# A change to a kernel

A Trainium2 kernel in raw Bass. Each change is traced through the code before it is run; then its result is given, and at the end why.

## The inputs

From the reference program:

~~~python
D_MODEL = 2048
BATCH = 1
SEQ = 256
DEPTH = 1
CHUNK = 64
EPS = 1e-5
SSD_EXPAND = 2
SSD_D_INNER = SSD_EXPAND * D_MODEL
SSD_HEAD_DIM = 64
SSD_HEADS = SSD_D_INNER // SSD_HEAD_DIM
SSD_GROUPS = 8
SSD_HEADS_PER_GROUP = SSD_HEADS // SSD_GROUPS
SSD_STATE = 128
SSD_CONV = 4
SSD_CONV_DIM = SSD_D_INNER + 2 * SSD_GROUPS * SSD_STATE
MLA_HEADS = 16
MLA_Q_RANK = 512
MLA_KV_RANK = 512
MLA_NOPE = 128
MLA_ROPE = 64
MLA_V = 128
MLA_QK = MLA_NOPE + MLA_ROPE
ROPE_THETA = 10000.0
Q_BLOCK = 128
N_BRANCH = 2
PEER_HEADS = 8
PEER_N_KEYS = 128
PEER_EXPERTS = PEER_N_KEYS * PEER_N_KEYS
PEER_TOPK = 16
PEER_D_KEY = 256
PEER_HALF = PEER_D_KEY // 2
PEER_TOKEN_BLOCK = 128
DEEPNORM_ALPHA = (2 * DEPTH) ** 0.25
DEEPNORM_BETA = (8 * DEPTH) ** -0.25
IN_WIDTHS = (SSD_D_INNER, SSD_CONV_DIM, SSD_HEADS, MLA_Q_RANK, MLA_KV_RANK, MLA_ROPE, N_BRANCH * D_MODEL)
IN_DIM = sum(IN_WIDTHS)
IN_OFFSETS = tuple(int(v) for v in np.cumsum(IN_WIDTHS)[:-1])
~~~

The reference program's inputs, by name, type and shape:

~~~text
x: float32 [1, 256, 2048]
c: float32 [1, 2048]
positions: int32 [1, 256]
w_ada: float32 [1, 2048, 12288]
b_ada: float32 [1, 12288]
w_in: float32 [1, 2048, 15488]
b_gate: float32 [1, 4096]
conv_w: float32 [1, 4, 6144]
conv_b: float32 [1, 6144]
dt_bias: float32 [1, 64]
A_log: float32 [1, 64]
D_skip: float32 [1, 64]
ssd_norm_w: float32 [1, 4096]
w_ssd_out: float32 [1, 4096, 2048]
q_norm_w: float32 [1, 512]
w_uq: float32 [1, 512, 3072]
kv_norm_w: float32 [1, 512]
w_ukv: float32 [1, 512, 4096]
w_mla_out: float32 [1, 2048, 2048]
w_mix_out: float32 [1, 2048, 2048]
ln1_g: float32 [1, 2048]
ln1_b: float32 [1, 2048]
peer_w_q: float32 [1, 2048, 2048]
peer_keys_1: float32 [1, 128, 128]
peer_keys_2: float32 [1, 128, 128]
peer_u: float32 [1, 16384, 2048]
peer_v: float32 [1, 16384, 2048]
ln2_g: float32 [1, 2048]
ln2_b: float32 [1, 2048]
~~~

## The kernel

This version passes the check below. Parts that the changes do not touch are left out, as marked.

~~~python
import math
from contextlib import ExitStack
import numpy as np
import concourse.bass as bass
from concourse import mybir
F32 = mybir.dt.float32
F32R = mybir.dt.float32r
U32 = mybir.dt.uint32
I32 = mybir.dt.int32
ALU = mybir.AluOpType
ACT = mybir.ActivationFunctionType
AX_X = mybir.AxisListType.X
ds = bass.ds
P = 128
D = 2048
SEQ = 256
BLK = SEQ // P
DC = D // P
EPS = 1e-5
SSD_IN = 2 * D
# ... lines 21 to 24 left out
CONV_DIM = SSD_IN + 2 * GROUPS * P
# ... lines 26 to 29 left out
NOPE, ROPE, MV = 128, 64, 128
PEER_HEADS, KEYS, TOPK = 8, 128, 16
ALPHA = 2 ** 0.25
SCALE = (NOPE + ROPE) ** -0.5
W = 512
# ... lines 35 to 37 left out
COL_X = SSD_IN
COL_B = COL_X + SSD_IN
COL_C = COL_B + GROUPS * P
COL_DT = SSD_IN + CONV_DIM
# ... lines 42 to 45 left out
COL_END = COL_G + 2 * D
S_Z, S_X, S_LOW, S_G = 0, 8, 16, 18
# ... lines 48 to 53 stand in the diff
PC_NW, PC_CB, PC_BG, PC_ADA = COLS_T1 + 96, COLS_T2, COLS_T2 + 48, COLS_T2 + 80
COLS_ALL = 360
# ... lines 56 to 62 left out
U_WQ, N_WQ = 202, 8
U_END = 218
# ... lines 65 to 71 stand in the diff
    c[:, C_ST:C_ST + P] = r[:, None] > r[None, :]
    c[:, C_ONE:C_ONE + P] = 1.0
    c[0, C_MK + 192:C_MK + 256] = -1e30
    c[0, C_MQ:C_MQ + 64] = 1.0
# ... lines 76 to 81 stand in the diff
        self.eng, self.sem, self.n, self.trips = eng, sem, 0, 0
    def step(self, ins):
        self.n += 1
        ins.then_inc(self.sem, 1)
    def wait(self, but=0):
        self.eng.wait_ge(self.sem, self.trips + self.n - but)
    def link(self, ins):
        self.step(ins)
        self.wait()
    def enter(self, i, per, first=0):
        self.trips, self.per, self.at = i * per - first * per, per, self.n
# ... lines 93 to 95 left out
def build(nc, a, out, stop="all"):
    ctx = ExitStack()
    with ctx:
        KB = 1024
        def at(name, offset, shape, dt=F32):
            return nc.alloc_sbuf_tensor_at(name, shape, dt, offset=SBUF_START + int(offset))
        small = [160]
        def sm(name, shape, dt=F32):
# ... lines 104 to 107 left out
        def sem(name):
            return ctx.enter_context(nc.semaphore(name))
        con = sm("con", [P, C_ALL])
# ... lines 111 to 120 left out
        cos2 = sm("cos2", [P, BLK, ROPE])
        sin2 = sm("sin2", [P, BLK, ROPE])
        keysT = sm("keysT", [P, 2, KEYS])
        st = sm("st", [P, 64])
        acc = sm("acc", [P, 2, W])
        bn = acc[:, 1, 0:48].rearrange("p (b k n) -> p b k n", k=4, n=6)
        ident = con[:, C_ID:C_ID + P]
        upper = con[:, C_UP:C_UP + P]
        strict = con[:, C_ST:C_ST + P]
        raw = at("raw", 14 * KB, [P, 4, 4, W])
        whi = at("whi", 46 * KB, [P, 2, 4, W], F32R)
        wlo = at("wlo", 62 * KB, [P, 2, 4, W], F32R)
# ... lines 133 to 139 stand in the diff
        xnT = at("xnT", 142 * KB, [P, DC, SEQ])
        oT = at("oT", 126 * KB, [P, DC, SEQ])
# ... lines 142 to 199 left out
        gtmp = at("gtmp", 190 * KB, [P, W])
        x1 = at("x1", 158 * KB, [P, BLK, D])
        ln1 = at("ln1", 174 * KB, [P, 2, D])
# ... lines 203 to 209 stand in the diff
        scur = at("scur", 94 * KB, [P, 2, KEYS])
        swork = at("swork", 95 * KB, [P, 2, KEYS])
        cand = at("cand", 96 * KB, [P, TOPK, TOPK])
        cwork = at("cwork", 97 * KB, [P, TOPK * TOPK])
        onehot = at("onehot", 98 * KB, [P, TOPK, TOPK])
        pk = lambda name, k, shape, dt=F32: at(name, 99 * KB + 128 * k, shape, dt)
        sval = pk("sval", 0, [P, 2, TOPK])
        sidx = pk("sidx", 1, [P, 2, TOPK], U32)
        sidf = pk("sidf", 2, [P, 2, TOPK])
# ... lines 219 to 236 stand in the diff
        psf = ps[:, :, :, :].rearrange("p a b n -> p (a b n)")
        raw_full = [sem(f"raw_full{j}") for j in range(4)]
        hi_ready = sem("hi_ready")
        lo_ready = sem("lo_ready")
        pe_used = sem("pe_used")
        params_in = sem("params_in")
        x_loaded = sem("x_loaded")
        ada_full = [sem(f"ada_full{j}") for j in range(ADA_BUFS)]
        con_in = sem("con_in")
# ... lines 246 to 251 left out
        ada2_full = [sem(f"ada2_full{j}") for j in range(4)]
        ada2_used = sem("ada2_used")
        ada3_full = [sem(f"ada3_full{j}") for j in range(2)]
# ... lines 255 to 258 left out
        ada_in_ready = sem("ada_in_ready")
# ... lines 260 to 332 left out
        h2_ready = sem("h2_ready")
# ... lines 334 to 336 left out
        qT_a = sem("qT_a")
        qT_v = sem("qT_v")
# ... lines 339 to 348 stand in the diff
        gelu_ready = sem("gelu_ready")
        row_full = [sem(f"row_full{j}") for j in range(ROWS)]
        row_used = sem("row_used")
# ... lines 352 to 356 left out
        fin_ready = sem("fin_ready")
        out_done = sem("out_done")
        held = sem("held")
        dve_step = sem("dve_step")
        act_step = sem("act_step")
        pool_step = sem("pool_step")
        probe_done = sem("probe_done")
# ... lines 364 to 369 stand in the diff
            return order.index(phase) <= upto
        last_unit = {"setup": U_LOW, "low": U_ATT, "att": U_MLA, "mla": U_SSD, "ssd": U_G0, "g0": U_SO,
# ... lines 372 to 382 stand in the diff
            def load(base, j, i, per, src):
                n = base + j
                sp_.wait_ge(lo_ready, i * per + (n + 1))
                sp_.sem_inc(held, 1)
                kcs, width = src.shape[1:]
                dst = raw[:, n % 4, :, 0:width] if kcs == 4 else \
# ... lines 389 to 395 stand in the diff
                    q0, j0 = divmod(n - ADA_BUFS, 8)
                    if j0 < ADA_V:
                        sp_.wait_ge(ada_used, q0 * ADA_V + j0 + 1)
                    else:
                        sp_.wait_ge(ada_pe_used, q0 * (8 - ADA_V) + j0 - ADA_V + 1)
                sp_.dma_start(ada1_in(n), a["p_ada1"][ds(n * P, P), :]).then_inc(ada_full[n % ADA_BUFS], 16)
# ... lines 402 to 448 left out
            if on("wq"):
                with sp_.Fori(0, 2) as i:
                    for u in range(8):
                        load(U_WQ, u, i, N_WQ, unit("p_pq", i * 8 + u))
            if not on("wq"):
# ... lines 454 to 462 stand in the diff
            mm = nc.tensor.matmul
            def wait_unit(base, j, i, per):
                pe.wait_ge(lo_ready, i * per + (base + j + 5))
            def token_unit(base, j, i, per, x_hi, x_lo, k0, klast, outs, width=W, kcs=4, used=True):
                wait_unit(base, j, i, per)
# ... lines 468 to 481 left out
            def channel_unit(base, j, i, per, x_hi, x_lo, k0, klast, tiles, kcs=4, used=True, width=P):
# ... lines 483 to 488 left out
                for kc in range(kcs):
                    k = k0 + kc
                    for o, c, first in tiles:
                        wh, wl = hi[:, kc, c:c + width], lo[:, kc, c:c + width]
                        mm(o, wh, x_hi[:, k, :], start=(k == 0 and first), stop=False, skip_group_check=True)
                        mm(o, wh, x_lo[:, k, :], start=False, stop=False, skip_group_check=True)
                        last = mm(o, wl, x_hi[:, k, :], start=False, stop=(k == klast), skip_group_check=True)
                if used:
                    last.then_inc(pe_used, 1)
# ... lines 498 to 504 stand in the diff
            pe.wait_ge(c_in, 16)
            nc.tensor.transpose(aux[:, 2, 0:DC], crow[:, :], ident[0:DC, 0:DC]).then_inc(c_turned, 1)
            pe.wait_ge(params_in, 16 * 17)
            for j, (first, n) in enumerate(((0, COLS_T1), (COLS_T1, P), (COLS_T2, COLS_ALL - COLS_T2))):
# ... lines 509 to 777 left out
            if on("all"):
# ... lines 779 to 802 stand in the diff
            S = Steps(act, act_step)
            def hi(base, j, i, per, cols_=W):
                n = base + j
                act.wait_ge(raw_full[n % 4], full_count(base, j, i, per))
                act.wait_ge(pe_used, i * per + (n + 1))
                F(whi[:, n % 2, :, 0:cols_], raw[:, n % 4, :, 0:cols_], ACT.Copy).then_inc(hi_ready, 1)
            def hi_flat(base, j, i, per, count):
                n = base + j
                act.wait_ge(raw_full[n % 4], full_count(base, j, i, per))
                act.wait_ge(pe_used, i * per + (n + 1))
# ... lines 813 to 818 left out
            def norm_root(number, b=0):
                act.wait_ge(var_ready, number)
                root(st[:, 46 + 4 * b:47 + 4 * b], st[:, 45 + 4 * b:46 + 4 * b], 1.0)
# ... lines 822 to 857 left out
            if on("low"):
# ... lines 859 to 866 left out
                def split_cn(s, norm_col, dst):
                    act.wait_ge(cn_turned, s + 1)
                    for t in range(RC):
                        F(dst[:, t, :], auxf[:, 1024 * s + t * SEQ:1024 * s + (t + 1) * SEQ], ACT.Copy,
                          scale=cols[:, norm_col + t:norm_col + t + 1]).then_inc(cn_hi_ready, 1)
# ... lines 872 to 901 left out
            if on("att"):
                with act.Fori(0, 4) as i:
# ... lines 904 to 931 left out
                    for t in range(4):
                        last = F(premix[:, ds(i * 4 + t, 1), :].rearrange("p a t -> p (a t)"),
                                 ps[:, 0, t // 2, (t % 2) * SEQ:(t % 2) * SEQ + SEQ], ACT.Sigmoid,
                                 bias=cols[:, ds(i * 4 + (PC_BG + DC + t), 1)])
# ... lines 936 to 1032 left out
            if on("h2"):
                for b in range(BLK):
                    norm_root(b + 3, b)
                for b in range(BLK):
                    act.wait_ge(x1_ready, b + 1)
                    total, minus_mean, square = (st[:, 52 + 3 * b + j:53 + 3 * b + j] for j in range(3))
                    F(ln2_junk[:, :], x1[:, b, :], ACT.Copy, accum_out=total).then_inc(ln2_step, 1)
                    act.wait_ge(ln2_step, 3 * b + 1)
                    F(minus_mean, total, ACT.Copy, scale=-1.0 / D).then_inc(ln2_step, 1)
                    act.wait_ge(ln2_step, 3 * b + 2)
                    F(ln2_junk[:, :], x1[:, b, :], ACT.Square, bias=minus_mean, accum_out=square).then_inc(ln2_step, 1)
                    act.wait_ge(ln2_step, 3 * b + 3)
                    root(st[:, 46 + 4 * b:47 + 4 * b], square, 1.0 / D)
                for b in range(BLK):
                    for q in range(4):
                        act.wait_ge(h2_turned, 4 * b + q + 1)
# ... lines 1049 to 1054 stand in the diff
                    F(score[:, 2 * s:2 * s + 2, :].rearrange("p h k -> p (h k)"), aux[:, 2 * (s % 2), :], ACT.Copy)\
                        .then_inc(score_a, 1)
                for s in range(4):
# ... lines 1058 to 1063 left out
                    F(qT[:, 4 * s:4 * s + 2, :].rearrange("p k t -> p (k t)"), ps[:, s % 2, 0, :], ACT.Copy)\
                        .then_inc(qT_a, 1)
                score_out(3)
# ... lines 1067 to 1090 stand in the diff
            S = Steps(dve, dve_step)
            link = S.link
            def lo(base, j, i, per, cols_=W):
                n = base + j
                dve.wait_ge(hi_ready, i * per + (n + 1))
                V.tensor_tensor(wlo[:, n % 2, :, 0:cols_], raw[:, n % 4, :, 0:cols_],
                                whi[:, n % 2, :, 0:cols_].bitcast(F32), ALU.subtract).then_inc(lo_ready, 1)
            def lo_flat(base, j, i, per, count):
                n = base + j
                dve.wait_ge(hi_ready, i * per + (n + 1))
                flat = lambda w: w.rearrange("p a b -> p (a b)")[:, 0:count]
# ... lines 1102 to 1105 left out
            def rsqrt(cols_, number):
                dve.wait_ge(std_ready, number)
                link(V.reciprocal(cols_, cols_))
            def stats(src, b=0):
                for k in range(4):
                    S.step(V.bn_stats(bn[:, b, k, :], src[:, k * W:(k + 1) * W]))
            def moments(b=0):
                S.wait()
                V.bn_aggr(st[:, 44 + 4 * b:46 + 4 * b], bn[:, b].rearrange("p a b -> p (a b)")).then_inc(var_ready, 1)
            def normalise(dst, src, number):
                stats(src)
                moments()
                rsqrt(st[:, 46:47], number)
                return V.tensor_scalar(dst, src, st[:, 44:45], st[:, 46:47], ALU.subtract, ALU.mult)
# ... lines 1120 to 1134 left out
            def ada1_chunks(q, first, end):
                if first == 0:
                    dve.wait_ge(acc_summed, q + 1)
                for j in range(first, end):
# ... lines 1139 to 1142 left out
                    for kc in range(2):
                        k = 2 * j + kc
                        src = tile[:, 2 * W * kc:2 * W * kc + 2 * W]
# ... lines 1146 to 1197 left out
            for k in range(2):
# ... lines 1199 to 1201 left out
                src = ang
# ... lines 1203 to 1435 left out
            if on("so"):
                dve.wait_ge(g0_ready, 4)
                with dve.Fori(0, 2) as i:
                    S.enter(i, 4)
                    for s in range(2):
# ... lines 1441 to 1443 left out
                        for k in range(2):
# ... lines 1445 to 1448 left out
                            V.tensor_tensor(premix[:, m, :], premix[:, m, :], gt, ALU.add).then_inc(premix_ready, 1)
                            dve.wait_ge(premix_ready, i * 4 + (2 * s + k + 1))
                S.leave(2)
            if on("mix"):
                for q in range(4):
                    dve.wait_ge(mx_hi_ready, q + 1)
# ... lines 1455 to 1461 stand in the diff
                        if (n, q) != (3, 3):
                            lo(U_MIX, 4 * s + q + 2, i, N_MIX)
# ... lines 1464 to 1496 left out
            if on("wq"):
                NEG = -3.0e38
                iota = con[:, C_IOTA:C_IOTA + TOPK]
                def top16(vals, idx, src, work):
# ... lines 1501 to 1508 left out
                    dve.sem_inc(held, 1)
                    link(V.max_index(idx[:, 8:16], vals[:, 8:16], work))
                def top_sides(head):
                    link(V.tensor_copy(scur[:, :, :].rearrange("p a b -> p (a b)"),
                                       score[:, ds(head, 1), :].rearrange("p a b -> p (a b)")))
                    for s in range(2):
                        top16(sval[:, s, :], sidx[:, s, :], scur[:, s, :], swork[:, s, :])
                def top_pairs(k):
                    link(V.tensor_copy(sidf[:, :, :], sidx[:, :, :]))
# ... lines 1518 to 1524 stand in the diff
                    for s in range(2):
                        link(V.tensor_tensor(onehot[:, :, :], tabf[:, s, :].unsqueeze(2).broadcast_to([P, TOPK, TOPK]),
# ... lines 1527 to 1539 stand in the diff
                    h0 = PEER_HEADS + 2 * s
                    V.tensor_copy(score[:, h0:h0 + 2, :].rearrange("p h k -> p (h k)"), aux[:, 2 * (s % 2) + 1, :])\
                        .then_inc(score_v, 1)
                for s in range(4):
                    for q in range(4):
# ... lines 1545 to 1548 left out
                        if (s, q) == (2, 0):
                            dve.wait_ge(score_a, 1)
                            top_sides(0)
# ... lines 1552 to 1618 stand in the diff
            S = Steps(pool, pool_step)
            def ada2(slab, q, in_ssd=False):
                for e in range(2):
                    j = 2 * q + e
                    if in_ssd:
                        pool.wait_ge(ada3_used, (slab - ADA_SSD) * 8 + (j + 1))
# ... lines 1625 to 1634 left out
            if on("ssd"):
# ... lines 1636 to 1639 left out
                with pool.Fori(0, 4) as i:
                    S.enter(i, 4)
                    for g in range(2):
# ... lines 1643 to 1659 left out
                        S.wait()
# ... lines 1661 to 1667 left out
                        ada2(grp + ADA_SSD, 3, True)
                S.leave(4)
# ... lines 1670 to 1718 stand in the diff
    return np.ascontiguousarray(w).reshape(-1, kcs * width)
def weights(inputs):
    w = {n: np.asarray(inputs[n])[0] for n in ("w_ada", "w_in", "w_uq", "w_ukv", "w_ssd_out", "w_mla_out",
                                               "w_mix_out", "peer_w_q")}
    w_in = w["w_in"]
# ... lines 1724 to 1730 stand in the diff
def kernel(**inputs):
# ... lines 1732 to 1743 left out
~~~

## The check

Each version is built for the chip and then run in the instruction-level simulator with its race detector on. The run must end, and the outputs must be finite and agree with the reference within bounds. A version can fail by a data race, a semaphore race, a deadlock, NaN or inf, wrong values, a read of memory that it has not written, or a refusal by the build. The simulator fills memory that was never written with NaN and refuses most reads of bytes that still belong to an earlier tile.

## Change 1, to the kernel above

~~~diff
--- before.py
+++ after.py
@@ -48,6 +48,7 @@
 C_ID, C_UP, C_ST, C_ONE, C_MK, C_MQ, C_IOTA, C_FREQ = 0, 128, 256, 384, 512, 768, 896, 912
 C_EPS = 944
 C_ALL = 945
+C_NIOTA = C_ALL
 COLS_T1, COLS_T2 = 120, 248
 PC_CW = (0, 48, COLS_T1, COLS_T1 + 48)
 PC_C, PC_QN, PC_KVN = 96, 112, 116
@@ -65,7 +66,7 @@
 ADA1, ADA_MLA, ADA_SSD, ADA_ALL = 8, 4, 8, 16
 QUARTERS, ADA_V, ADA_BUFS = 4, 7, 5
 def constants():
-    c = np.zeros((P, C_ALL), np.float32)
+    c = np.zeros((P, C_ALL + P), np.float32)
     r = np.arange(P)
     c[:, C_ID:C_ID + P] = np.eye(P)
     c[:, C_UP:C_UP + P] = r[:, None] <= r[None, :]
@@ -76,6 +77,7 @@
     c[:, C_IOTA:C_IOTA + TOPK] = np.arange(TOPK)
     c[:, C_FREQ:C_FREQ + 32] = (10000.0 ** (-np.arange(0, ROPE, 2) / ROPE)).astype(np.float32)
     c[:, C_EPS] = EPS
+    c[:, C_NIOTA:C_NIOTA + P] = -r
     return c
 class Steps:
     def __init__(self, eng, sem):
@@ -133,7 +135,7 @@
         h_hi = at("h_hi", 78 * KB, [P, DC, SEQ], F32R)
         h_lo = at("h_lo", 94 * KB, [P, DC, SEQ], F32R)
         adabc = at("adabc", 78 * KB, [P, 4, D])
-        gate1, shift2, scale2, gate2 = (adabc[:, j, :] for j in range(4))
+        gate1, shift2, scale2 = (adabc[:, j, :] for j in range(3))
         premix = at("premix", 110 * KB, [P, DC, SEQ])
         h2 = at("h2", 110 * KB, [P, BLK, D])
         x_in = at("x_in", 126 * KB, [P, BLK, D])
@@ -203,7 +205,6 @@
         mtmp = at("mtmp", 190 * KB, [P, W])
         ln2_junk = at("ln2_junk", 126 * KB, [P, D])
         qT = at("qT", 192 * KB, [P, DC, SEQ])
-        ln2 = at("ln2", 174 * KB, [P, 2, D])
         ROWS = 8
         rrow = at("rrow", 14 * KB, [P, ROWS, D])
         score = at("score", 78 * KB, [P, BLK * PEER_HEADS, 2 * KEYS])
@@ -219,18 +220,35 @@
         tpos = pk("tpos", 3, [P, TOPK], U32)
         tab = pk("tab", 4, [P, 2, TOPK], U32)
         tabf = pk("tabf", 5, [P, 2, TOPK])
-        tsel = pk("tsel", 6, [P, 2, TOPK])
         tval = pk("tval", 7, [P, 2, TOPK])
         eidf = pk("eidf", 8, [P, TOPK])
-        eid = pk("eid", 9, [P, 2, TOPK], U32)
         ngm = pk("ngm", 10, [P, 2])
         gex = pk("gex", 11, [P, 2, TOPK])
         gsum = pk("gsum", 12, [P, 2])
         dots = pk("dots", 13, [P, 2, TOPK])
         gel = pk("gel", 14, [P, 2, TOPK])
-        wgt = pk("wgt", 15, [P, 2, TOPK])
-        diag = acc[:, 0, :].rearrange("p (j n k) -> p j n k", j=2, n=2)
-        fin = at("fin", 192 * KB, [P, D])
+        SEL = PEER_HEADS * TOPK
+        w_all = acc[:, 0, 0:BLK * SEL]
+        eid_all = acc[:, 0, BLK * SEL:2 * BLK * SEL].bitcast(U32)
+        sides = at("sides", 190 * KB, [P, 2, BLK * SEL])
+        niota = cos2[:, :, :].rearrange("p b n -> p (b n)")
+        selT = at("selT", 206 * KB, [P, 3, P])
+        OHT, OHB = 4, P // 4
+        oh = [at("oh0", 102 * KB, [P, 2, 2, OHT, P]), at("oh1", 70 * KB, [P, 2, 2, OHT, P])]
+        QA = 96
+        wt = [[at("wt0", 126 * KB, [P, KEYS, P])],
+              [at("wt1a", 78 * KB, [P, QA, P]), at("wt1b", 190 * KB, [P, KEYS - QA, P])]]
+        def wt_parts(b):
+            return list(zip((0, QA), wt[b]))
+        def wt_column(b, q):
+            return wt[b][0][:, q, :] if b == 0 or q < QA else wt[b][1][:, q - QA, :]
+        DV, NVU = D // 2, KEYS // 2
+        vrow = at("vrow", 14 * KB, [P, ROWS, D - DV])
+        vden = at("vden", 46 * KB, [P, 4, 2, DV])
+        x1b = at("x1b", 78 * KB, [P, BLK, D])
+        gate2b = at("gate2b", 94 * KB, [P, D])
+        ln2 = at("ln2", 126 * KB, [P, 2, D])
+        fin = at("fin", 142 * KB, [P, BLK, D])
         ps = ctx.enter_context(nc.psum_tensor("ps", [P, 2, 2, W], F32))
         aux = ctx.enter_context(nc.psum_tensor("aux", [P, 4, W], F32))
         auxf = aux[:, :, :].rearrange("p b n -> p (b n)")
@@ -339,10 +357,20 @@
         score_done = sem("score_done")
         score_a = sem("score_a")
         score_v = sem("score_v")
-        diag_ready = sem("diag_ready")
-        row_used_pe = sem("row_used_pe")
-        sums_read = sem("sums_read")
-        ln2_in = sem("ln2_in")
+        iota_in = sem("iota_in")
+        x1_stored = sem("x1_stored")
+        w_ready = sem("w_ready")
+        sel_turned = sem("sel_turned")
+        selT_ready = sem("selT_ready")
+        square_done = sem("square_done")
+        hot_done = sem("hot_done")
+        oh_ready = sem("oh_ready")
+        wt_done = sem("wt_done")
+        wt_read = sem("wt_read")
+        vden_full, vden_before = ada_full[:4], [16 * len(range(j, 8 * QUARTERS, ADA_BUFS)) for j in range(4)]
+        vden_used = sem("vden_used")
+        vrow_used = sem("vrow_used")
+        last_in = sem("last_in")
         expert_ready = sem("expert_ready")
         top_ready = sem("top_ready")
         gate_exp = sem("gate_exp")
@@ -364,6 +392,7 @@
         def unit(name, u, kcs=4):
             return a[name][ds(u * P, P), :].rearrange("p (kc n) -> p kc n", kc=kcs)
         ada_rows = nc.dram_tensor("ada_rows", (1, ADA_ALL * W), F32, kind="Internal").ap()
+        x1_kept = nc.dram_tensor("x1_kept", (SEQ, D), F32, kind="Internal").ap()
         order = ["setup", "low", "att", "mla", "ssd", "g0", "so", "mix", "h2", "wq", "all"]
         upto = order.index(stop)
         def on(phase):
@@ -372,11 +401,6 @@
                      "so": U_MIX, "mix": U_WQ, "h2": U_WQ, "wq": U_END, "all": U_END}[stop]
         def full_count(base, j, i, per):
             return 16 * ((base + j) // 4 + 1) + i * (16 * (per // 4))
-        PE_ROWS = tuple(TOPK + e for e in (3, 7, 11, 15))
-        NPE, NDVE = len(PE_ROWS), 2 * TOPK - len(PE_ROWS)
-        def rows_done(r, pe):
-            n = r // (2 * TOPK) * NPE + sum(x <= r % (2 * TOPK) for x in PE_ROWS)
-            return n if pe else r + 1 - n
         block = ctx.enter_context(nc.Block())
         @block.sync
         def _(sp_):
@@ -389,7 +413,7 @@
                     raw[:, n % 4].rearrange("p a b -> p (a b)")[:, 0:kcs * width].rearrange(
                         "p (kc n) -> p kc n", kc=kcs)
                 sp_.dma_start(dst, src).then_inc(raw_full[n % 4], 16)
-            sp_.dma_start(con[:, :], a["consts"]).then_inc(con_in, 16)
+            sp_.dma_start(con[:, :], a["consts"][:, 0:C_ALL]).then_inc(con_in, 16)
             def ada1_chunk(q, j):
                 n = 8 * q + j
                 if n >= ADA_BUFS:
@@ -454,9 +478,24 @@
                 for k in range(2):
                     load(last_unit, k, 0, 0, unit("p_in", k))
             if on("all"):
+                for u in range(NVU):
+                    if u < 4:
+                        sp_.wait_ge(row_used, ROWS + BLK * SEL - 4 + u + 1)
+                    else:
+                        sp_.wait_ge(vden_used, u - 3)
+                    if u == 3:
+                        sp_.wait_ge(wt_done, BLK * OHB)
+                    sp_.dma_start(vden[:, u % 4], a["p_vd"][u * P:(u + 1) * P, :].rearrange("p (q n) -> p q n", q=2))\
+                        .then_inc(vden_full[u % 4], 16)
+                    if u == 44:
+                        for b in range(BLK):
+                            sp_.dma_start(x1b[:, b, :], x1_kept[b * P:(b + 1) * P, :]).then_inc(last_in, 16)
+                        sp_.dma_start(gate2b[:, :], ada_rows[:, 3 * D:4 * D].broadcast_to([P, D])).then_inc(last_in, 16)
+                        for k, n in enumerate(("ln2_g", "ln2_b")):
+                            sp_.dma_start(ln2[:, k, :], a[n].broadcast_to([P, D])).then_inc(last_in, 16)
                 for b in range(BLK):
                     sp_.wait_ge(fin_ready, b + 1)
-                    sp_.dma_start(out[0, b * P:(b + 1) * P, :], fin[:, :]).then_inc(out_done, 16)
+                    sp_.dma_start(out[0, b * P:(b + 1) * P, :], fin[:, b, :]).then_inc(out_done, 16)
                 sp_.wait_ge(out_done, 16 * BLK)
         @block.tensor
         def _(pe):
@@ -498,7 +537,6 @@
             def slab_tiles(buf):
                 return [(ps[:, buf, t // 2, (t % 2) * SEQ:(t % 2) * SEQ + SEQ], t * P, t % 2 == 0) for t in range(4)]
             pe.sem_inc(pe_used, 2)
-            pe.sem_inc(row_used_pe, NPE)
             pe.sem_inc(diff_done, 2)
             pe.sem_inc(acc_summed, 2)
             pe.wait_ge(con_in, 16)
@@ -779,24 +817,30 @@
                 pe.wait_ge(score_a, 4)
                 pe.wait_ge(score_v, 4)
                 for b in range(BLK):
-                    if b:
-                        pe.wait_ge(sums_read, 1)
-                    def pair(i, first):
-                        for k in range(2):
-                            head = PEER_HEADS * b + k
-                            for j, x in enumerate(PE_ROWS):
-                                r = head * 2 * TOPK + x
-                                pe.wait_ge(diag_ready, i * 4 + (head * 2 + j // 2 + 1))
-                                pe.wait_ge(row_full[r % ROWS],
-                                           i * (16 * 4 * TOPK // ROWS) + 16 * (r // ROWS + 1))
-                                for n in range(4):
-                                    last = mm(aux[:, n, :], diag[:, j // 2, j % 2, :],
-                                              rrow[:, r % ROWS, n * W:n * W + W], start=(first and k == 0 and j == 0),
-                                              stop=False, skip_group_check=True)
-                                last.then_inc(row_used_pe, 1)
-                    pair(0, True)
-                    with pe.Fori(1, 4) as i:
-                        pair(i, False)
+                    pe.wait_ge(w_ready, PEER_HEADS * (b + 1))
+                    for k in range(3):
+                        src = w_all[:, b * SEL:(b + 1) * SEL] if k == 2 else sides[:, k, b * SEL:(b + 1) * SEL]
+                        last = nc.tensor.transpose(aux[:, 2, k * P:k * P + P], src, ident)
+                    last.then_inc(sel_turned, 1)
+                    for n in range(OHB):
+                        m = b * OHB + n
+                        pe.wait_ge(oh_ready, m + 1)
+                        if m >= 2:
+                            pe.wait_ge(wt_read, m - 1)
+                        for t in range(OHT):
+                            last = mm(aux[:, n % 2, t * P:t * P + P], oh[b][:, n % 2, 0, t, :], oh[b][:, n % 2, 1, t, :],
+                                      start=True, stop=True)
+                        last.then_inc(wt_done, 1)
+                pe.wait_ge(wt_read, BLK * OHB)
+                for u in range(NVU):
+                    pe.wait_ge(vden_full[u % 4], vden_before[u % 4] + 16 * (u // 4 + 1))
+                    for q in range(2):
+                        for b in range(BLK):
+                            for n in range(DV // W):
+                                last = mm(aux[:, 2 * b + n, :], wt_column(b, 2 * u + q),
+                                          vden[:, u % 4, q, n * W:n * W + W],
+                                          start=(u == 0 and q == 0), stop=(u == NVU - 1 and q == 1))
+                    last.then_inc(vden_used, 1)
         @block.scalar
         def _(act):
             F = nc.scalar.activation
@@ -1049,6 +1093,8 @@
                         F(h2_hi[:, 4 * q:4 * q + 4, b * P:b * P + P],
                           (auxf, psf)[b][:, q * W:q * W + W].rearrange("p (k t) -> p k t", t=P), ACT.Copy)\
                             .then_inc(h2_hi_ready, 1)
+                for b in range(BLK):
+                    nc.scalar.dma_start(x1_kept[b * P:(b + 1) * P, :], x1[:, b, :]).then_inc(x1_stored, 16)
             if on("wq"):
                 def score_out(s):
                     act.wait_ge(score_done, s + 1)
@@ -1067,24 +1113,64 @@
             if on("all"):
                 act.wait_ge(score_v, 4)
                 act.wait_ge(score_a, 4)
-                for b in range(BLK):
-                    def gate(n_expr, k):
-                        act.wait_ge(top_ready, n_expr)
-                        F(gex[:, k, :], tval[:, k, :], ACT.Exp, bias=ngm[:, k:k + 1], accum_out=gsum[:, k:k + 1])\
-                            .then_inc(gate_exp, 1)
-                    if b == 0:
-                        gate(1, 0)
-                    def pair(i, last_one):
+                def gate(n_expr, k):
+                    act.wait_ge(top_ready, n_expr)
+                    F(gex[:, k, :], tval[:, k, :], ACT.Exp, bias=ngm[:, k:k + 1], accum_out=gsum[:, k:k + 1])\
+                        .then_inc(gate_exp, 1)
+                def gelu(rows_expr, k):
+                    act.wait_ge(row_used, rows_expr)
+                    F(gel[:, k, :], dots[:, k, :], ACT.Gelu).then_inc(gelu_ready, 1)
+                def turned(b):
+                    act.wait_ge(sel_turned, b + 1)
+                    F(selT[:, 0:2, :].rearrange("p k t -> p (k t)"), aux[:, 2, 0:2 * P], ACT.Copy, scale=-1.0)
+                    F(selT[:, 2, :], aux[:, 2, 2 * P:3 * P], ACT.Copy).then_inc(selT_ready, 1)
+                def weights_out(b, n):
+                    act.wait_ge(wt_done, b * OHB + n + 1)
+                    for q0, tile in wt_parts(b):
+                        nq = tile.shape[1]
+                        last = F(tile[:, :, n * OHT:n * OHT + OHT],
+                                 aux[:, n % 2, :].rearrange("p (t q) -> p q t", t=OHT)[:, q0:q0 + nq, :], ACT.Copy)
+                    last.then_inc(wt_read, 1)
+                def one_hots(n):
+                    if n >= 2:
+                        act.wait_ge(wt_done, n - 1)
+                    o = oh[0][:, n % 2]
+                    for t in range(OHT):
                         for k in range(2):
-                            act.wait_ge(row_used, i * (2 * NDVE) + (ROWS + (PEER_HEADS * b + k) * NDVE + TOPK))
-                            F(gel[:, k, :], dots[:, k, :], ACT.Gelu).then_inc(gelu_ready, 1)
-                            if not (last_one and k == 1):
-                                gate(i * 2 + (PEER_HEADS * b + k + 2), 1 - k)
-                    with act.Fori(0, 4 - b) as i:
-                        pair(i, False)
-                    if b:
-                        pair(3, True)
-                    norm_root(b + 5)
+                            last = F(o[:, k, t, :], niota, ACT.Square, scale=-1.0,
+                                     bias=selT[:, k, n * OHT + t:n * OHT + t + 1])
+                    last.then_inc(square_done, 1)
+                    act.wait_ge(square_done, n + 1)
+                    flat = o.rearrange("p k t i -> p (k t i)")
+                    F(flat, flat, ACT.Relu, scale=-1.0, bias=con[:, C_ONE:C_ONE + 1]).then_inc(hot_done, 1)
+                    act.wait_ge(hot_done, n + 1)
+                    for t in range(OHT):
+                        last = F(o[:, 1, t, :], o[:, 1, t, :], ACT.Copy, scale=selT[:, 2, n * OHT + t:n * OHT + t + 1])
+                    last.then_inc(oh_ready, 1)
+                gate(1, 0)
+                with act.Fori(0, 4) as i:
+                    for k in range(2):
+                        gelu(i * (2 * TOPK) + (ROWS + (k + 1) * TOPK), k)
+                        gate(i * 2 + (k + 2), 1 - k)
+                act.wait_ge(iota_in, 16)
+                act.wait_ge(x1_stored, 16 * BLK)
+                turned(0)
+                act.wait_ge(selT_ready, 1)
+                per = OHB // PEER_HEADS
+                for g in range(PEER_HEADS):
+                    for n in range(per * g, per * g + per):
+                        one_hots(n)
+                        if n:
+                            weights_out(0, n - 1)
+                    gelu(ROWS + (PEER_HEADS + g + 1) * TOPK, g % 2)
+                    if g < PEER_HEADS - 1:
+                        gate(PEER_HEADS + g + 2, 1 - g % 2)
+                weights_out(0, OHB - 1)
+                turned(1)
+                for n in range(OHB):
+                    weights_out(1, n)
+                for b in range(BLK):
+                    norm_root(b + 5, b)
         @block.vector
         def _(dve):
             V = nc.vector
@@ -1455,7 +1541,7 @@
                     V.tensor_tensor(mx_lo[:, 4 * q:4 * q + 4, :], premix[:, 4 * q:4 * q + 4, :],
                                     mx_hi[:, 4 * q:4 * q + 4, :].bitcast(F32), ALU.subtract).then_inc(mx_split, 1)
                 dve.wait_ge(res_in, 16 * 4)
-                dve.wait_ge(ada_in_ready, 16 * 4)
+                dve.wait_ge(ada_in_ready, 16 * 3)
                 for n in range(4):
                     i, s = n // 2, n % 2
                     for q in range(4):
@@ -1518,7 +1604,8 @@
                     link(V.tensor_tensor(cand[:, :, :], sval[:, 0, :].unsqueeze(2).broadcast_to([P, TOPK, TOPK]),
                                          sval[:, 1, :].unsqueeze(1).broadcast_to([P, TOPK, TOPK]), ALU.add))
                     top16(tval[:, k, :], tpos, cand[:, :, :].rearrange("p a b -> p (a b)"), cwork[:, :])
-                def top_experts(k):
+                def top_experts(k, group):
+                    g16 = ds(group * TOPK, TOPK)
                     S.step(V.tensor_scalar(tab[:, 0, :], tpos[:, :], 4, None, ALU.logical_shift_right))
                     link(V.tensor_scalar(tab[:, 1, :], tpos[:, :], 15, None, ALU.bitwise_and))
                     link(V.tensor_copy(tabf[:, :, :], tab[:, :, :]))
@@ -1527,13 +1614,14 @@
                                              iota.unsqueeze(1).broadcast_to([P, TOPK, TOPK]), ALU.is_equal))
                         link(V.tensor_tensor(onehot[:, :, :], onehot[:, :, :],
                                              sidf[:, s, :].unsqueeze(1).broadcast_to([P, TOPK, TOPK]), ALU.mult))
-                        link(V.tensor_reduce(tsel[:, s, :], onehot[:, :, :], AX_X, ALU.add))
-                    link(V.scalar_tensor_tensor(eidf[:, :], tsel[:, 0, :], float(KEYS), tsel[:, 1, :], ALU.mult, ALU.add))
-                    V.tensor_copy(eid[:, k, :], eidf[:, :]).then_inc(expert_ready, 1)
+                        link(V.tensor_reduce(sides[:, s, g16], onehot[:, :, :], AX_X, ALU.add))
+                    link(V.scalar_tensor_tensor(eidf[:, :], sides[:, 0, g16], float(KEYS), sides[:, 1, g16],
+                                                ALU.mult, ALU.add))
+                    V.tensor_copy(eid_all[:, g16], eidf[:, :]).then_inc(expert_ready, 1)
                     V.tensor_scalar(ngm[:, k:k + 1], tval[:, k, 0:1], -1.0, None, ALU.mult).then_inc(top_ready, 1)
                 def use_row(r0, e, n_trip):
                     r = r0 + e
-                    dve.wait_ge(row_full[r % ROWS], n_trip * (16 * 4 * TOPK // ROWS) + 16 * (r // ROWS + 1))
+                    dve.wait_ge(row_full[r % ROWS], n_trip * (16 * 2 * TOPK // ROWS) + 16 * (r // ROWS + 1))
                     return rrow[:, r % ROWS, :]
                 def score_out(s):
                     dve.wait_ge(score_done, s + 1)
@@ -1552,67 +1640,91 @@
                         if (s, q) == (2, 2):
                             top_pairs(0)
                         if (s, q) == (3, 0):
-                            top_experts(0)
+                            top_experts(0, 0)
                     slab_done(U_WQ, 4 * s + 3, 0, 0)
                     V.tensor_copy(qT[:, 4 * s + 2:4 * s + 4, :].rearrange("p k t -> p (k t)"), ps[:, s % 2, 1, :])\
                         .then_inc(qT_v, 1)
                 score_out(3)
             if on("all"):
-                dve.wait_ge(ln2_in, 32)
                 dve.wait_ge(qT_a, 4)
-                for b in range(BLK):
-                    link(V.memset(psf, 0.0))
-                    dve.wait_ge(score_a, 4)
-                    base = b * PEER_HEADS * 2 * TOPK
+                dve.wait_ge(score_a, 4)
+                for b in range(BLK):
                     def pair(i, last_one, i_sem):
                         for k in range(2):
-                            r0 = base + k * 2 * TOPK
+                            group = i * 2 + (PEER_HEADS * b + k)
                             for e in range(TOPK):
-                                row = use_row(r0, e, i_sem)
+                                row = use_row((PEER_HEADS * b + k) * TOPK, e, i_sem)
                                 last = V.tensor_tensor_reduce(row, row, h2[:, b, :], 1.0, 0.0, ALU.mult, ALU.add,
                                                               dots[:, k, e:e + 1])
                                 last.then_inc(row_used, 1)
                             if not (last_one and k == 1):
-                                top_sides(i * 2 + (PEER_HEADS * b + k + 1))
+                                top_sides(group + 1)
                                 top_pairs(1 - k)
-                                top_experts(1 - k)
+                                top_experts(1 - k, group + 1)
                             dve.wait_ge(gate_exp, i_sem * 2 + (PEER_HEADS * b + k + 1))
                             link(V.reciprocal(st[:, 48 + k:49 + k], gsum[:, k:k + 1]))
                             dve.wait_ge(gelu_ready, i_sem * 2 + (PEER_HEADS * b + k + 1))
-                            link(V.scalar_tensor_tensor(wgt[:, k, :], gel[:, k, :], st[:, 48 + k:49 + k],
-                                                        gex[:, k, :], ALU.mult, ALU.mult))
-                            head = PEER_HEADS * b + k
-                            for j in range(2):
-                                dve.wait_ge(row_used_pe, i_sem * (2 * NPE) + (NPE + head * NPE - 2 + 2 * j))
-                                for n in range(2):
-                                    e = PE_ROWS[2 * j + n] - TOPK
-                                    last = V.tensor_scalar(diag[:, j, n, :], ident, wgt[:, k, e:e + 1], None, ALU.mult)
-                                last.then_inc(diag_ready, 1)
-                            mine = [e for e in range(TOPK) if TOPK + e not in PE_ROWS]
-                            for n, e in enumerate(mine):
-                                row = use_row(r0 + TOPK, e, i_sem)
-                                if n:
-                                    dve.wait_ge(row_used, i_sem * (2 * NDVE) + (ROWS + rows_done(r0 + TOPK + mine[n - 1], False)))
-                                V.scalar_tensor_tensor(psf, row, wgt[:, k, e:e + 1], psf, ALU.mult, ALU.add)\
-                                    .then_inc(row_used, 1)
+                            V.scalar_tensor_tensor(w_all[:, ds(group * TOPK, TOPK)], gel[:, k, :], st[:, 48 + k:49 + k],
+                                                   gex[:, k, :], ALU.mult, ALU.mult).then_inc(w_ready, 1)
                     with dve.Fori(0, 4 - b) as i:
-                        S.enter(i, 2 * 30)
+                        S.enter(i, 2 * 29)
                         pair(i, False, i)
                     S.leave(4 - b)
                     if b:
                         pair(3, True, 3)
-                    dve.wait_ge(row_used, ROWS + (b + 1) * PEER_HEADS * NDVE)
-                    dve.wait_ge(row_used_pe, NPE + (b + 1) * PEER_HEADS * NPE)
-                    if b:
-                        dve.wait_ge(out_done, 16)
-                    link(V.tensor_copy(fin[:, :], auxf))
-                    dve.sem_inc(sums_read, 1)
-                    link(V.tensor_tensor(fin[:, :], fin[:, :], psf, ALU.add))
-                    link(V.scalar_tensor_tensor(fin[:, :], gate2, 1.0, fin[:, :], ALU.add, ALU.mult))
-                    link(V.scalar_tensor_tensor(fin[:, :], x1[:, b, :], ALPHA, fin[:, :], ALU.mult, ALU.add))
-                    link(normalise(fin[:, :], fin[:, :], 17 + b))
-                    link(V.tensor_tensor(fin[:, :], fin[:, :], ln2[:, 0, :], ALU.mult))
-                    V.tensor_tensor(fin[:, :], fin[:, :], ln2[:, 1, :], ALU.add).then_inc(fin_ready, 1)
+                def add_row(r):
+                    o = ps[:, r // SEL, :, :].rearrange("p a n -> p (a n)")
+                    row, w = vrow[:, r % ROWS, :], w_all[:, r:r + 1]
+                    dve.wait_ge(row_full[r % ROWS], 16 * ((BLK * SEL + r) // ROWS + 1))
+                    if r % SEL == 0:
+                        last = V.tensor_scalar(o, row, w, None, ALU.mult)
+                    else:
+                        dve.wait_ge(vrow_used, r)
+                        last = V.scalar_tensor_tensor(o, row, w, o, ALU.mult, ALU.add)
+                    last.then_inc(vrow_used, 1)
+                dve.wait_ge(w_ready, BLK * PEER_HEADS)
+                dve.wait_ge(iota_in, 16)
+                dve.wait_ge(selT_ready, 2)
+                dve.wait_ge(row_used, ROWS + BLK * SEL)
+                for n in range(OHB):
+                    if n >= 2:
+                        dve.wait_ge(wt_done, OHB + n - 1)
+                    o = oh[1][:, n % 2]
+                    t4 = slice(n * OHT, n * OHT + OHT)
+                    link(V.tensor_tensor(o, niota.unsqueeze(1).unsqueeze(1).broadcast_to([P, 2, OHT, P]),
+                                         selT[:, 0:2, t4].unsqueeze(3).broadcast_to([P, 2, OHT, P]), ALU.is_equal))
+                    V.tensor_tensor(o[:, 1], o[:, 1], selT[:, 2, t4].unsqueeze(2).broadcast_to([P, OHT, P]), ALU.mult)\
+                        .then_inc(oh_ready, 1)
+                    add_row(n)
+                for r in range(OHB, BLK * SEL):
+                    add_row(r)
+                dve.wait_ge(last_in, 16 * 5)
+                dve.wait_ge(vrow_used, BLK * SEL)
+                for b in range(BLK):
+                    S.step(V.scalar_tensor_tensor(fin[:, b, DV:D], gate2b[:, DV:D], 1.0,
+                                                  ps[:, b, :, :].rearrange("p a n -> p (a n)"), ALU.add, ALU.mult))
+                S.wait()
+                for b in range(BLK):
+                    S.step(V.scalar_tensor_tensor(fin[:, b, DV:D], x1b[:, b, DV:D], ALPHA, fin[:, b, DV:D],
+                                                  ALU.mult, ALU.add))
+                dve.wait_ge(vden_used, NVU)
+                for b in range(BLK):
+                    S.step(V.scalar_tensor_tensor(fin[:, b, 0:DV], gate2b[:, 0:DV], 1.0,
+                                                  aux[:, 2 * b:2 * b + 2, :].rearrange("p a n -> p (a n)"), ALU.add, ALU.mult))
+                S.wait()
+                for b in range(BLK):
+                    S.step(V.scalar_tensor_tensor(fin[:, b, 0:DV], x1b[:, b, 0:DV], ALPHA, fin[:, b, 0:DV],
+                                                  ALU.mult, ALU.add))
+                S.wait()
+                for b in range(BLK):
+                    stats(fin[:, b, :], b)
+                    moments(b)
+                for b in range(BLK):
+                    rsqrt(st[:, 46 + 4 * b:47 + 4 * b], 17 + b)
+                    link(V.scalar_tensor_tensor(fin[:, b, :], fin[:, b, :], st[:, 44 + 4 * b:45 + 4 * b], ln2[:, 0, :],
+                                                ALU.subtract, ALU.mult))
+                    V.scalar_tensor_tensor(fin[:, b, :], fin[:, b, :], st[:, 46 + 4 * b:47 + 4 * b], ln2[:, 1, :],
+                                           ALU.mult, ALU.add).then_inc(fin_ready, 1)
         @block.gpsimd
         def _(pool):
             G = nc.gpsimd
@@ -1670,49 +1782,43 @@
             if on("mix"):
                 pool.wait_ge(pe_used, U_SO + 2)
                 pool.wait_ge(row_stored, 16 * (ADA_ALL + 1))
-                for k in range(4):
+                for k in range(3):
                     G.dma_start(adabc[:, k, :], ada_rows[:, k * D:(k + 1) * D].broadcast_to([P, D]))\
                         .then_inc(ada_in_ready, 16)
+                G.dma_start(niota, a["consts"][:, C_NIOTA:C_NIOTA + P]).then_inc(iota_in, 16)
                 pool.wait_ge(premix_ready, 8)
                 for b in range(BLK):
                     G.dma_start(x1[:, b, :], a["x"][0, b * P:(b + 1) * P, :]).then_inc(res_in, 16)
                 for k, n in enumerate(("ln1_g", "ln1_b")):
                     G.dma_start(ln1[:, k, :], a[n].broadcast_to([P, D])).then_inc(res_in, 16)
             if on("h2"):
-                pool.wait_ge(ada_in_ready, 16 * 4)
+                pool.wait_ge(ada_in_ready, 16 * 3)
                 G.tensor_scalar(scale2, scale2, 1.0, None, ALU.add).then_inc(scale_plus, 1)
             if on("all"):
-                pool.wait_ge(h2_ready, BLK)
-                for k, n in enumerate(("ln2_g", "ln2_b")):
-                    G.dma_start(ln2[:, k, :], a[n].broadcast_to([P, D])).then_inc(ln2_in, 16)
-                for b in range(BLK):
-                    base = b * PEER_HEADS * 2 * TOPK
-                    def pair(i):
-                        for k in range(2):
-                            pool.wait_ge(expert_ready, i * 2 + (PEER_HEADS * b + k + 1))
-                            for s, table in enumerate(("peer_u", "peer_v")):
-                                for e in range(TOPK):
-                                    r = base + (2 * k + s) * TOPK + e
-                                    if b == 0 and r in (0, 1):
-                                        pool.wait_ge(lo_ready, U_END + 3 + r)
-                                    if b == 0 and r == 4:
-                                        pool.wait_ge(pe_used, U_END + 2)
-                                    x = (r - ROWS) % (2 * TOPK)
-                                    if x in PE_ROWS:
-                                        pool.wait_ge(row_used_pe, i * (2 * NPE) + (NPE + rows_done(r - ROWS, True)))
-                                    else:
-                                        pool.wait_ge(row_used, i * (2 * NDVE) + (ROWS + rows_done(r - ROWS, False)))
-                                    pool.sem_inc(held, 1)
-                                    G.indirect_dma_start(
-                                        out=rrow[:, r % ROWS, :], out_offset=None, in_=a[table][0],
-                                        in_offset=bass.IndirectOffsetOnAxis(ap=eid[:, k, e:e + 1], axis=0))\
-                                        .then_inc(row_full[r % ROWS], 16)
-                    with pool.Fori(0, 4) as i:
-                        pair(i)
+                def gather(dst, table, r):
+                    pool.sem_inc(held, 1)
+                    return G.indirect_dma_start(
+                        out=dst, out_offset=None, in_=table,
+                        in_offset=bass.IndirectOffsetOnAxis(ap=eid_all[:, r:r + 1], axis=0))
+                for r in range(BLK * SEL):
+                    if r % TOPK == 0:
+                        pool.wait_ge(expert_ready, r // TOPK + 1)
+                    if r in (0, 1):
+                        pool.wait_ge(lo_ready, U_END + 3 + r)
+                    if r == 4:
+                        pool.wait_ge(pe_used, U_END + 2)
+                    pool.wait_ge(row_used, r + 1)
+                    gather(rrow[:, r % ROWS, :], a["peer_u"][0], r).then_inc(row_full[r % ROWS], 16)
+                for r in range(BLK * SEL):
+                    if r < ROWS:
+                        pool.wait_ge(row_used, ROWS + BLK * SEL - ROWS + r // 2 + 1)
+                    else:
+                        pool.wait_ge(vrow_used, r - ROWS + 1)
+                    gather(vrow[:, r % ROWS, :], a["p_vg"], r).then_inc(row_full[r % ROWS], 16)
     return nc
 INPUTS = ("x", "c", "positions", "b_ada", "b_gate", "conv_w", "conv_b", "dt_bias", "A_log", "D_skip",
           "ssd_norm_w", "q_norm_w", "kv_norm_w", "ln1_g", "ln1_b", "peer_keys_1", "peer_keys_2",
-          "peer_u", "peer_v", "ln2_g", "ln2_b")
+          "peer_u", "ln2_g", "ln2_b")
 def packed(w, width=W, kcs=4):
     k, n = w.shape
     w = w.reshape(k // (kcs * P), kcs, P, n // width, width).transpose(3, 0, 2, 1, 4)
@@ -1724,7 +1830,10 @@
     wide = np.concatenate([w_in[:, COL_Z:COL_B], w_in[:, COL_QA:COL_KR], w_in[:, COL_G:COL_END]], axis=1)
     narrow = np.concatenate([w_in[:, COL_DT:COL_QA], w_in[:, COL_KR:COL_G]], axis=1)
     first = w["w_ada"][:, :2 * D].reshape(D, 2, QUARTERS, W).transpose(0, 2, 1, 3).reshape(D, 2 * D)
-    return {"p_ada1": packed(first, 2 * W, 2), "p_ada": packed(w["w_ada"][:, 2 * D:]), "p_in": packed(wide), "p_bc": packed(w_in[:, COL_B:COL_DT], P, DC),
+    v = np.asarray(inputs["peer_v"])[0]
+    dense = v[:, :D // 2].reshape(KEYS, KEYS // 2, 2, D // 2).transpose(1, 0, 2, 3)
+    return {"p_vd": np.ascontiguousarray(dense).reshape(-1, D), "p_vg": np.ascontiguousarray(v[:, D // 2:]),
+            "p_ada1": packed(first, 2 * W, 2), "p_ada": packed(w["w_ada"][:, 2 * D:]), "p_in": packed(wide), "p_bc": packed(w_in[:, COL_B:COL_DT], P, DC),
             "p_dk": packed(narrow, 64, DC), "p_uq": packed(w["w_uq"], 2 * QH), "p_ukv": packed(w["w_ukv"], 2 * KVH),
             "p_so": packed(w["w_ssd_out"]), "p_mo": packed(w["w_mla_out"]), "p_mix": packed(w["w_mix_out"]),
             "p_pq": packed(w["peer_w_q"])}
~~~

### Trace

1. The hunks in order.
- Constants: `consts` grows by 128 columns holding `-r`; `con` still receives columns 0 to 944.
- Tiles: `gate2` and `diag` go. `sides`, `w_all`, `eid_all`, `niota` (over `cos2`), `selT`, `oh`, `wt`, `vrow`, `vden`, `x1b` and `gate2b` come. `ln2` and `fin` move.
- Semaphores: the PE-row ones go; `w_ready`, `wt_done`, `vrow_used` and others come. `vden_full` reuses `ada_full`.
- Sync: 64 `vden` loads, five late loads, two stores.
- PE: transposes, one-hot products, dense product into `aux`.
- ACT: store of `x1`, gates, one-hots, weight copies.
- DVE: up-rows, `add_row`, final norm.
- Pool: 256 gathers of `peer_u`, then 256 of `p_vg`.
- Host: `p_vd` and `p_vg`.

2. Space, in KiB. `wt0` is 128*128*4 = 64: 126 to 190. `sides` is 190 to 192. `wt1a` is 78 to 126 and `wt1b` 190 to 206. `selT` is 206 to 207.5, inside the old extent of `qT` (192 to 208). `vrow` is 14 to 46, `vden` 46 to 78, `oh1` 70 to 78 and `oh0` 102 to 110. The top does not grow.

3. Could the new tiles hit live data? `oh0` lies where `gate2` was, and only three slices of `adabc` are now loaded. `wt0` covers `x1`; ACT waits `x1_stored` for 32 before writing it. `wt1` covers `score`, `h2`, the small tiles, `oh0` and `sides`. ACT reaches it through `wt_done` 33, which follows `oh_ready` 33. DVE gives that only after its up-rows and `selT_ready` 2, hence after PE's transposes of `sides`. Closed.

4. Late tiles. At u = 44 sync has waited `vden_used` 41, so q = 0 to 81 is consumed. A column is 512 bytes, so `x1b` covers q 0 to 31 of `wt1a`, `gate2b` q 32 to 47, `ln2` q 0 to 31 of `wt0` and `fin` q 32 to 63. All are consumed. DVE writes `fin` after `last_in` 80, five loads of 16. Closed.

5. `vden`. Slot 3 shares bytes with `oh1`, and `if u == 3` waits `wt_done` 64. Slots 0 to 3 sit on `rrow` 4 to 7, and the first waits cover rows 252 to 255. From u = 4, `vden_used` u-3 means that unit u-4 is done. `vden_before` counts 7, 7, 6 and 6 earlier loads; 32 chunks over 5 buffers agree. Each semaphore has one `vden` load in flight.

6. Is there a cycle between PE and ACT in block 0? `one_hots(n)` waits `wt_done` n-1; `weights_out(n-1)` follows it. PE at m = 2 needs `wt_read` 1, given after `one_hots(1)`. At n = 31, PE needs `wt_read` 30, given before `one_hots(31)`. The gates run ahead by one head: the loop's last `gate` is 9, the first head of block 1, which DVE makes in trip 3. At g = 6 the gate is 16; at g = 7 none is called. No cycle.

7. `oh_ready` has two incrementers. ACT gives 1 to 32, and DVE starts only after `selT_ready` 2, which ACT gives after its thirty-second. Ordered. `S.enter(i, 2 * 29)` matches the old 30 less the one `link` that became `w_ready`.

8. Values. ACT forms (i - side)^2, then relu(1 - that); DVE compares `-i` with `-side`. PE sums over the 128 selections, giving key1 on partitions and key2 along the row. `weights_out` turns this to [key1, q, token]. The host's `dense` puts expert i*128 + 2u + q at row u*128 + i. The mapping agrees.

9. PSUM. Four `start=True, stop=True` products share a bank; each clears only bits and none accumulates later, as the Trainium skill's PSUM page allows. The dense product opens four groups in four distinct banks after `wt_read` 64. `add_row` works in `ps`, away from `aux`, and has one PSUM input. Closed.

10. The up gathers. The slot is r % 8, and `pool.wait_ge(row_used, r + 1)` starts from a preset of 8, so row r goes out after row r-8 is used. DVE waited that row's `row_full` before using it, so one gather per semaphore is in flight. `use_row` expects 64 per trip: 32 rows over 8 slots at 16. Row 249 is on `row_full[1]`, awaited at 16*(249//8 + 1) = 512.

11. The first down gathers. The wait is `row_used, ROWS + BLK * SEL - ROWS + r // 2 + 1`.
- r = 0: 257, so with the preset removed rows 0 to 248 are used. It writes bytes 14 to 18 KiB, in `rrow` slot 0, which row 248 freed. Its semaphore is `row_full[0]`, whose row 248 is consumed. Sound.
- r = 1: 257 again. Bytes 18 to 22 are the other half of slot 0, so memory is sound. The semaphore is `row_full[1]`, whose last up-row is 249, and this wait does not cover it.
- r = 7: 260, rows to 251 used. Bytes 42 to 46 lie in slot 3. The semaphore is `row_full[7]`, whose last up-row is 255.
So the memory schedule halves the slot index while the semaphore index does not.

12. Does anything else order row 249's landing before down gather 1 is issued? Both come from the Pool queue, where row 249's gather is only issued earlier. DVE's wait for row 249 comes after its use of row 248, which is what releases Pool. The intervening waits of Pool are on `row_used` only, and `held` is a sequencer increment. Nothing found.

13. Consequence. `row_full[1]` stands at 496 with two increments of 16 possible, while DVE waits for 512. The Trainium skill's DMA page says that engines finish independently, that two DMAs through one engine are not ordered, and that two DMAs in flight on one semaphore can meet a wait with a mixture of their counts. So `use_row` for row 249 can be released by part of down row 1. The same holds for slots 2 to 7. DVE normally consumes behind an eight-deep prefetch, so row 249 has probably landed and the values may be right; the ordering is still missing.

14. Later down rows: r >= 8 waits `vrow_used` r-7, so the same slot's preceding down row was awaited and used. The overlap is confined to r = 1 to 7.

15. End. `last_in`, `vrow_used` 256 and `vden_used` 64 precede the final reads. `moments` 0 and 1 raise `var_ready`, and ACT's `norm_root(b + 5, b)` answers at 17 and 18. `fin` has a slot per block. The last users of `cos2` stand in omitted lines, so no verdict rests there.

16. Weighing. Memory overlays, counts, shapes and arithmetic close. The one unclosed place is the first down gathers sharing `row_full[1]` to `row_full[7]` with up-rows 249 to 255 that may still be in flight, where a wait can be met by either gather's increments. The uncertainty is whether the detector treats gathers of one Pool queue as ordered; the chip's rules do not. The forecast is a semaphore race.

Verdict before the run: it fails with a semaphore race (chance of passing: 35 in 100).

### Result

The version failed with a semaphore race.

~~~text
SemaphoreRace: DVE (I-13901) waits for semaphore $233 row_full1 >= 512, which can be met by Pool (I-16525) (incremented it to 512) and also by Pool (I-16565) (incremented it to 528): on hardware the wait may pass after either.
~~~

## Trying a fix

Step 11 found this: down gather 1 (I-16565, raising `row_full1` to 528) waits only for row 248's use, so it is unordered with DVE's wait for row 249 at 512. Each down gather must wait for use of the up-row on its own semaphore, rows 249 to 255 likewise.

~~~diff
--- before.py
+++ after.py
@@ -1812,5 +1812,5 @@
                 for r in range(BLK * SEL):
                     if r < ROWS:
-                        pool.wait_ge(row_used, ROWS + BLK * SEL - ROWS + r // 2 + 1)
+                        pool.wait_ge(row_used, ROWS + BLK * SEL - ROWS + r + 1)
                     else:
                         pool.wait_ge(vrow_used, r - ROWS + 1)
~~~

Down gather r now waits `row_used` 257 + r, which DVE reaches by using up-row 248 + r, after its wait on the same `row_full`. The old memory guard is kept, because r is never below r // 2. The largest count is 264, the preset 8 plus 256, so it is reached without any down row and no deadlock arises. The remaining risk is a second fault in the many new overlays or semaphores that this message hid. Chance of passing: 82 in 100.

The patched version passed the check.

The run confirms that with `r + 1` the check finds no semaphore race and no second fault; the patched version was not run on a chip. The patch cures the fault. It gives up an overlap: down gathers 1 to 7 go out later, up to four up-rows later for gather 7. Separate semaphores for the down rows, set in `add_row` and in the last `gather`, would keep it. The forecast's "Down gather r now waits `row_used` 257 + r" is true of r = 0 to 7; later ones wait on `vrow_used`.

## Why change 1 failed

A wait for at least a count stays sound when an increment that it did not count is ordered after the wait, or after the increments that it counted. Down rows 1 to 7 had neither order against the up-rows on their semaphores. The Trainium skill's DMA page gives the hardware side: early engine completions of a second DMA can fill the count, so a chip could read a partly landed up-row. Before the change, each gather waited for the use of row r - `ROWS`, which shared its semaphore.

The trace in hindsight. Step 11 decided it by separating the byte slot from the semaphore index, and steps 12 and 13 followed it to the missing order. Step 13's remark that row 249 "has probably landed" is a guess and was not measured. The result settles step 16's doubt: the increments of two gathers of one Pool queue on one semaphore do not count as ordered by the queue alone. Step 15 left the last users of `cos2` to omitted lines; the patched version keeps that placement and passes the simulator. The trace named no second fault, and none showed.

To carry over. When a new stream of DMAs reuses an old stream's per-slot semaphores, check two orders for each of its first loads. It must come after the last use of the bytes that it overwrites. It must also come after the old stream's last wait on that semaphore, or after the increments that this wait counts. Where the slots differ in size, as here, the first order does not give the second.
